# A change to a kernel

A Trainium2 kernel in raw Bass. Each change is traced through the code before it is run; then its result is given, and at the end why.

## The inputs

From the reference program:

~~~python
D_MODEL = 1024
BATCH = 1
SEQ = 256
DEPTH = 1
HEAD_DIM = 64
CONV_CH = 256
CONV_WIDTH = 31
N_Q_HEADS = 12
N_KV_HEADS = 4
Q_PER_KV = N_Q_HEADS // N_KV_HEADS
NSA_WIDTH = N_Q_HEADS * HEAD_DIM
MIX_WIDTH = CONV_CH + NSA_WIDTH
KV_WIDTH = N_KV_HEADS * HEAD_DIM
CMP_LEN = 32
CMP_STRIDE = 16
CMP_HIDDEN = 256
SEL_BLOCK = 64
SEL_TOPK = 8
WINDOW = 512
Q_BLOCK = 64
N_BRANCH = 3
FORCED_BONUS = 1000.0
D_FF = -(-8 * D_MODEL // (3 * 256)) * 256
IN_COLS = 2 * CONV_CH + NSA_WIDTH + 6 * KV_WIDTH + N_BRANCH * N_Q_HEADS
EPS = 1e-6
DEPTH_2 = 2
N_MIXERS = 2
N_RWKV_LAYERS = (DEPTH_2 + 1) // 2
N_DSA_LAYERS = DEPTH_2 // 2
N_META = 16
D_FF_2 = 2816
NORM_EPS = 1e-6
ROPE_DIM = HEAD_DIM // 4
ROPE_THETA = 500000.0
RWKV_HEADS = D_MODEL // HEAD_DIM
D_DECAY_LORA = 64
D_AAA_LORA = 64
D_GATE_LORA = 160
RWKV_LN_EPS = 64e-5
ATT_HEADS = D_MODEL // HEAD_DIM
ATT_KV_HEADS = 4
ATT_GROUP = ATT_HEADS // ATT_KV_HEADS
IDX_HEADS = 8
IDX_DIM = 64
TOPK_MAX = 256
Q_BLOCK_2 = 128
def setup_inputs(seed=0):
    out = dict(first_inputs(seed))
    for name, value in second_inputs(seed + 1).items():
        if name != "x":
            out[name + "_2"] = value
    return out
def setup_inputs(seed=0):
    import zlib
    import numpy as np
    out = dict(_drawn_inputs(seed))
    spreads = {}
    factors = {'conv_b': 3.152,
     'conv_ln_b': 4.774,
     'cmp_k_pe': 4.954,
     'rk_w1_2': 3.674,
     'rk_w2_2': 3.62,
     'rk_k_k_2': 3.376,
     'rk_lnx_g_2': 3.051,
     'rk_lnx_b_2': 2.901,
     'at_q_g_2': 8.0,
     'at_k_g_2': 8.0}
    for name, (base, spread) in spreads.items():
        noise = np.random.default_rng([zlib.crc32(name.encode()), seed]).standard_normal(out[name].shape)
        drawn = base * np.exp(spread * noise) if base else spread * noise
        out[name] = jnp.asarray(drawn.astype(out[name].dtype))
    for name, factor in factors.items():
        out[name] = (out[name] * factor).astype(out[name].dtype)
    return out
~~~

## The kernel

This version passes the check below. Parts that the changes do not touch are left out, as marked.

~~~python
from contextlib import ExitStack
import numpy as np
import concourse.bass as bass
from concourse import mybir
F32 = mybir.dt.float32
F32R = mybir.dt.float32r
ALU = mybir.AluOpType
ACT = mybir.ActivationFunctionType
AX = mybir.AxisListType
P = 128
T1 = 256
T2 = 272
NM = 16
KT = 8
DFF = 2816
MT = DFF // P
CS = (16, 128, 128)
C0 = (0, 16, 144)
NC = 3
KW = [a + b for a, b in zip(C0, CS)]
# ... lines 21 to 26 stand in the diff
WS = (55, 55, 54, 54, 54)
W0 = (0, 55, 110, 164, 218)
# ... lines 29 to 46 left out
def consts():
    groups = [([], {}), ([], {}), ([], {}), ([], {})]
    def put(g, name, a):
        parts, at = groups[g]
        a = np.asarray(a, np.float32)
        full = np.zeros((P, a.shape[1]), np.float32)
        full[:a.shape[0]] = a
        at[name] = sum(x.shape[1] for x in parts)
        parts.append(full)
# ... lines 56 to 73 left out
    put(2, "before", s6 < t6)
# ... lines 75 to 120 left out
    at, n = {}, 0
# ... lines 122 to 139 left out
def v3(ap, a):
    return ap.rearrange("p (a b) -> p a b", a=a)
# ... lines 142 to 155 left out
    def at(self, off, n, rows=P):
        return self.hi[0:rows, off:off + n], self.lo[0:rows, off:off + n]
def build(nc, out, wdram, cdram, pdram, xdram, mdram, CW, CAT, PAT, NPAR):
    with ExitStack() as ctx:
        def alloc(scope, name, n, dt=F32, side="left"):
            return scope.enter_context(nc.sbuf_tensor(name, [P, n], dt, side=side))
        def pair(scope, name, n, side="left"):
            return Pair(alloc(scope, name + "_hi", n, F32R, side), alloc(scope, name + "_lo", n, F32R, side))
        def sem(name):
            return ctx.enter_context(nc.semaphore(name))
# ... lines 166 to 172 left out
        whi = alloc(ctx, "w_hi", NSPL * CH, F32R)
        wlo = alloc(ctx, "w_lo", NSPL * CH, F32R)
# ... lines 175 to 207 left out
        PR, ftmp = [None] * 5, [None] * 5
        def ffn_memory(f):
            with ExitStack() as s:
                PR[f] = pair(s, f"f{f}_prod", MT * T2)
                ftmp[f] = v3(alloc(s, f"f{f}_tmp", 9 * T2)[:, :], 9)
        ffn_memory(0)
        ffn_memory(1)
        scX.close()
        sB, sE = ctx.enter_context(ExitStack()), ctx.enter_context(ExitStack())
        csg[2] = alloc(sB, "cs2", CW[2])
        with ExitStack() as sH:
# ... lines 219 to 232 left out
        sP = ctx.enter_context(ExitStack())
# ... lines 234 to 236 left out
        XS = [pair(sP, f"xs{i}", KT * T2) for i in range(2)]
        LP = pair(sP, "lora", 2 * T2)
# ... lines 239 to 242 left out
        sK = ctx.enter_context(ExitStack())
# ... lines 244 to 249 left out
        GB = [v4(alloc(sK, f"GB{z}", 1536)[:, :], 2, 4) for z in range(2)]
        with ExitStack() as sG:
            GB.append(v4(alloc(sG, "GB2", 1536)[:, :], 2, 4))
        gp_ = alloc(sK, "gp", 1536, F32R)
        GP = Pair(gp_[:, 0:2 * T2], gp_[:, 2 * T2:4 * T2])
        GK = [v4(alloc(sK, f"GK{z}", 1536)[:, :], 2, 4) for z in range(2)]
        gT = v3(hn_[:, 0:KT * T2], KT)
        sK.close()
        ysq, yrs = sq_, rs_
        sE.close()
# ... lines 260 to 266 stand in the diff
        KK = v3(alloc(sD, "KK", 2 * T2)[:, :], 2)
        QI = v3(alloc(sD, "QI", 4 * T2)[:, :], 4)
        KI = v3(alloc(sD, "KI", T2)[:, :], 1)
        Vt = v3(alloc(sD, "Vt", NC * 264)[:, :], NC)
        rsT2 = alloc(sD, "rsT2", NC)
        oT = v3(alloc(sD, "oT", KT * T2)[:, :], KT)
        rtmp = v3(alloc(sD, "rtmp", 4 * T2)[:, :], 4)
        sqr = v3(alloc(sD, "sqr", 3 * T2)[:, :], 3)
        f16 = alloc(sD, "f16", T2)
# ... lines 276 to 285 stand in the diff
        X3 = pair(ctx, "x3", KT * T2, "right")
        sD.close()
        ffn_memory(4)
        def con(g, name, n, rows=P):
            return csg[g][0:rows, CAT[g][name]:CAT[g][name] + n]
        def par(*key, i=0, rows=P, n=1):
            o = PAT[key] + i
            return pr[0:rows, o:o + n]
# ... lines 294 to 298 left out
        RT = con(3, "RT", P)
        bonus = con(1, "Bc", 360)
# ... lines 301 to 310 stand in the diff
            return v3(x[:, k, 0:112], 2)[:, :, off:off + 55], v3(x[:, k, 112:T2 + NW], 3)[:, :, off:off + 54]
        def masked(c, l):
# ... lines 313 to 317 left out
        def every_pair(ap):
            return ap.unsqueeze(1).unsqueeze(1).to_broadcast([P, 2, 4, ap.shape[-1]])
# ... lines 320 to 322 left out
            s = sR2[c][:, j // 2 * 2 + z, :]
            return v3(s[:, 0:4 * KW[c]], 4), s[:, 4 * KW[c]:4 * KW[c] + 4], s[:, 4 * KW[c] + 4:4 * KW[c] + 8]
# ... lines 325 to 330 stand in the diff
        banks = [Bank(psum[i], sem(f"s_bank{i}")) for i in range(8)]
        s_raw = [sem(f"s_raw{i}") for i in range(NRAW)]
        s_hi, s_lo = sem("s_hi"), sem("s_lo")
# ... lines 334 to 357 left out
        s_rope = sem("s_rope")
# ... lines 359 to 363 left out
        def tensor(pe):
            free = list(banks)
            raised, seen = Tally(), {"chunk": -1, "c": 0, "pos": 0}
# ... lines 367 to 371 left out
            def closed(b, name):
                b.n += 1
                taken[name] = (b.sem, b.n)
                where[name] = b.ap
                free.append(b)
            def tiles(name, key, rows, cols, kp=P, filled=False):
                at = []
                for k0 in rows:
                    for n0, w in cols:
                        if seen["pos"] + w > CH:
                            seen["c"], seen["pos"] = seen["c"] + 1, 0
                        at.append((seen["c"], seen["pos"], w))
                        plan.append((seen["c"], seen["pos"], key, k0, kp, (n0, w), w))
                        seen["pos"] += w
# ... lines 386 to 394 stand in the diff
                    pe.wait_ge(s_lo, c + 1)
                    seen["chunk"] = c
            def ends(i, name=None, chunk=None):
                i.then_inc(s_mm, raised.one())
                if name is not None:
                    done[name] = raised.n
                if chunk is not None:
                    ended[chunk] = raised.n
            def mm(o, lhsT, rhs, start=True, stop=True):
                return pe.matmul(o, lhsT, rhs, start=start, stop=stop)
            def mm3(o, lhs, rhs, start, stop):
                mm(o, lhs[0], rhs[0], start, False)
                mm(o, lhs[0], rhs[1], False, False)
                return mm(o, lhs[1], rhs[0], False, stop)
            def tr(o, a, n):
                return pe.transpose(o, a, ident[0:n, 0:n])
            def dense(name, X, T, kt, key, n0, nw, parts=None, kp=P, xo=0, halves=None):
                b = opened()
                for k, (c, end, w) in enumerate(tiles(name, key, range(0, kt * P, P), [(n0, nw)], kp)):
# ... lines 414 to 418 left out
                    i = mm3(b.ap[0:nw, 0:T], w, X.at(xo + k * T2, T, kp), k == 0, k == kt - 1)
# ... lines 420 to 422 left out
            def spread(name, src16, k):
                b = opened()
                ends(mm(b.ap[:, 0:src16.shape[-1]], ETH[:, k, :], src16), name)
                closed(b, name)
            def norm_sum(i, T):
                b = opened()
                pe.wait_ge(s_acc, 7 * i + 7)
                ends(mm(b.ap[:, 0:T], ones, sq_[:, 0:T]), ("norm", i))
                closed(b, ("norm", i))
            def feed_forward(f, X, T, w1, w2, parts, stat):
                for m in range(MT):
# ... lines 434 to 437 left out
                for n in range(KT):
                    dense(("down", f, n), PR[f], T, MT, w2, n * P, P, (s_pl, MT * f) if n == 0 else None)
# ... lines 440 to 743 left out
            def turned(c, l):
                b = opened()
                level_entered(c, l)
                for q in range(4):
                    i = pe.transpose(b.ap[:, q * 128:q * 128 + 128], DL[c % 2][:, 2 * q:2 * q + 2, :].rearrange("p a b -> p (a b)"), ident)
                ends(i, ("t", c, l))
                closed(b, ("t", c, l))
# ... lines 751 to 947 left out
            def scores2(j):
                c, g = pairs2[j]
                for k in range(4):
                    bb = [opened(), opened()]
                    if c == 2:
                        pe.wait_ge(s_rope, 5 + 2 + 2 * g + k + 1)
                    for z in range(2):
                        i = mm(bb[z].ap[:, 0:KW[c]], Q[64 * z:64 * z + 64, 2 * g + k, C0[c]:KW[c]], KK[64 * z:64 * z + 64, g // 2, 0:KW[c]])
                    ends(i, ("bs", j, k))
                    for z in range(2):
                        closed(bb[z], ("bs", j, k, z))
# ... lines 959 to 969 left out
            def outputs2(j):
# ... lines 971 to 974 left out
                for kc in range(c + 1):
                    for z in range(2):
                        pe.wait_ge(*taken["bt", j, z, kc])
                        i = mm(b.ap[64 * z:64 * z + 64, 0:512], Vt[0:CS[kc], kc, (g + z) * 64:(g + z) * 64 + 64], turned2(j, z, kc),
# ... lines 979 to 999 stand in the diff
            def key_sum(n):
# ... lines 1001 to 1003 left out
                ends(mm(bc["hs"].ap[0:16, 0:T2], EH[:, n, :], sqr[:, n, 0:T2], n == 0, n == 1), ("hs", n))
# ... lines 1005 to 1009 left out
            def query_sums(n):
# ... lines 1011 to 1014 left out
                for c in (1, 2):
                    i = mm(bc["hs"].ap[:, (c - 1) * 8 + m % 4 * 2:(c - 1) * 8 + m % 4 * 2 + 2],
                           sqr[:, n % 3, C0[c] - NM:C0[c] - NM + P], EH[:, 0, 0:2])
# ... lines 1018 to 1020 left out
            def turned(n):
                if n < 2:
# ... lines 1023 to 1029 stand in the diff
            key_sum(0)
            dense(("ix", 0), X2, T2, KT, "at_i", 0, P)
# ... lines 1032 to 1036 left out
            ends(i, "rsT2")
            closed(b, "rsT2")
# ... lines 1039 to 1048 stand in the diff
                xh, xl = X2.at(k * T2, T2)
                for c in range(NC):
                    s_, n = C0[c], CS[c]
                    i = mm3(bs[c].ap[0:n, 0:264], (xh[:, s_:s_ + n], xl[:, s_:s_ + n]), w, k == 0, k == KT - 1)
                if end:
                    ends(i, "vw" if k == KT - 1 else None, c_)
# ... lines 1055 to 1062 stand in the diff
                dense(("qk", n), X2, T1, KT, "at_qk", n * P, P, xo=NM)
                if n > 2:
                    turned(n - 1)
# ... lines 1066 to 1068 left out
                if n == 8:
                    scores2(0)
            turned(9)
            query_sums(9)
            weights2(0)
            scores2(1)
# ... lines 1075 to 1082 stand in the diff
            outputs2(3)
# ... lines 1084 to 1102 stand in the diff
                dst = sq_[:, 0:T] if k == 0 else sq_[:, (1 + k % 2) * T2:(1 + k % 2) * T2 + T]
                if k >= 3:
# ... lines 1105 to 1109 left out
                act.activation(dst, src, ACT.Square).then_inc(s_sqr, 1)
# ... lines 1111 to 1114 left out
            def feed_forward(f, T, name, following, before_down=None):
                for m in range(MT):
                    o = m % 3 * 3
                    t1, t2, t3 = (ftmp[f][:, o + z, 0:T] for z in range(3))
# ... lines 1119 to 1124 left out
                    act.wait_ge(s_t3, MT * f + m + 1)
                    act.activation(PR[f].at(m * T2, T)[0], t3, ACT.Copy).then_inc(s_ph, 1)
# ... lines 1127 to 1133 stand in the diff
                    act.wait_ge(*ready)
                    if n == 0:
                        act.wait_ge(s_mm, free)
                    act.activation(X.at(n * T2, T)[0], src[:, n, :], ACT.Copy, scale=par(*key, i=n)).then_inc(s_xh, 1)
# ... lines 1138 to 1140 left out
            for k in range(KT):
# ... lines 1142 to 1146 left out
                if k == 1:
                    upper(0)
# ... lines 1149 to 1287 left out
            def meta_part():
                act.wait_ge(s_mm, max(done["wo", KT - 1], done["up", 0, MT - 1]))
                act.wait_ge(s_meta, 16)
                for k in range(KT):
                    act.activation(X1.at(k * T2, NM)[0], h[:, k, 0:NM], ACT.Copy, scale=par("norm_g_2", 0, 0, i=k)).then_inc(s_jmh, 1)
                act.activation(v3(jq[:, 1, 0:NM * KT], KT), h[:, :, 0:NM], ACT.Square).then_inc(s_jms, 1)
            def joint(n):
                s = 1 + n % 2
                act.wait_ge(*taken["down", 0, n])
                if n == 0:
                    act.wait_ge(s_jrs, 1)
                act.activation(X1.at(n * T2 + NM, T1)[0], hx[:, n, :], ACT.Copy, scale=gains[n]).then_inc(s_xh, 1)
# ... lines 1300 to 1314 left out
            def second_down(n):
                act.wait_ge(*taken["down", 1, n])
# ... lines 1317 to 1320 left out
            act.wait_ge(*taken["down", 1, KT - 1])
# ... lines 1322 to 1409 left out
            def tokens(name, c):
# ... lines 1411 to 1415 left out
                dst = {"tv": by_half(tokV[c % 3]), "tk": GK[c % 2][:, :, :, 2 * n:2 * n + 64], "tb": GB[c % 3][:, :, :, 2 * n:2 * n + 64]}[name]
# ... lines 1417 to 1530 left out
            def behind(f, i, X, key):
                step = normed(i, X, key, h, T2, done["up", f, MT - 1])
                return lambda n: step(n, taken["down", f, n])
            feed_forward(2, T2, lambda: root({"slot": 1, "n": 3}, T2), behind(2, 4, X2, ("norm_g_2", 1, 0)))
            feed_forward(3, T2, lambda: root({"slot": 0, "n": 4}, T2), behind(3, 5, X2, ("norm_g_2", 1, 1)))
            idx = [(c, hh) for c in (2, 1) for hh in range(8)]
            def index(z):
                c, hh = idx[z]
# ... lines 1539 to 1542 left out
                took(("idx", z), act.activation(rel[0:nq, z % 4, 0:kw], psum_of("idx", z)[0:nq, 0:kw], ACT.Relu))
            jobs = [KK[:, i, :] for i in range(2)] + [Q[:, i, NM:T2] for i in range(8)]
            def projected(n):
                w = T2 if n < 2 else T1
                act.wait_ge(s_mm, done["qk", n])
                if n >= 3:
                    act.wait_ge(s_mm, done["hs", n - 3])
                act.activation(sqr[:, n % 3, 0:w], psum_of("qk", n)[:, 0:w], ACT.Square).then_inc(s_qq, 1)
                took(("qk", n), act.activation(jobs[n], psum_of("qk", n)[:, 0:w], ACT.Copy,
                                               scale=par("at_k_g_2" if n < 2 else "at_q_g_2", 0)))
# ... lines 1553 to 1571 stand in the diff
                n = CS[c]
                took(("vw", c), act.activation(Vt[0:n, c, :], psum_of("vw", c)[0:n, 0:264], ACT.Copy, scale=rsT2[0:n, c:c + 1]))
# ... lines 1574 to 1580 stand in the diff
                if n == 7:
                    query_root(0)
# ... lines 1583 to 1602 left out
            def rounded2(j, k0):
                act.wait_ge(*taken["bv", j])
                for k in range(k0, k0 + 4):
                    act.activation(X2.at(k * T2 + NM, T1)[0], oT[:, k, NM:T2], ACT.Copy).then_inc(s_xh, 1)
# ... lines 1607 to 1621 left out
            for n in range(KT):
                ahead(("ao", n))
                step(n, taken["ao", n])
            feed_forward(4, T1, lambda: root({"slot": 0, "n": 6}, T1), lambda n: None)
        def vector(dve):
            at, own = {"c": 0, "x": 0}, Tally()
            def lower(c):
# ... lines 1629 to 1640 stand in the diff
                at["x"] += 1
                dve.wait_ge(s_xh, at["x"])
                hi, lo = X.at(off, T)
                dve.scalar_tensor_tensor(out=lo, in0=src, scalar=col, in1=hi.bitcast(F32), op0=ALU.mult,
                                         op1=ALU.subtract).then_inc(s_xl, 1)
            def rest(X, k, src, T):
# ... lines 1647 to 1649 left out
                dve.tensor_tensor(lo, src, hi.bitcast(F32), ALU.subtract).then_inc(s_xl, 1)
# ... lines 1651 to 1664 left out
            def feed_forward(f, hv, T, factor, scale, following, between=None, before_down=None):
                for m in range(MT):
                    o = m % 3 * 3
                    t1, t2, t3 = (ftmp[f][:, o + z, 0:T] for z in range(3))
# ... lines 1669 to 1674 left out
                    if m >= 3:
                        dve.wait_ge(s_pl, MT * f + m - 2)
# ... lines 1677 to 1679 left out
                    dve.wait_ge(s_silu, MT * f + m + 1)
                    took(("up", f, m), dve.tensor_tensor(t1, psum_of("up", f, m)[:, 0:T], rs, ALU.mult))
                    if m:
                        product_rest(f, m - 1, T)
                product_rest(f, MT - 1, T)
# ... lines 1685 to 1691 stand in the diff
                        op1=ALU.add))
                    if n:
                        following(n - 1)
                following(KT - 1)
            def product_rest(f, m, T):
                t3 = ftmp[f][:, m % 3 * 3 + 2, 0:T]
                hi, lo = PR[f].at(m * T2, T)
                dve.wait_ge(s_ph, MT * f + m + 1)
                dve.tensor_tensor(lo, t3, hi.bitcast(F32), ALU.subtract).then_inc(s_pl, 1)
            dve.wait_ge(s_par, 16)
            for k in range(KT):
                if k == 2:
                    rest_scaled(X1, T2, hx[:, 1, :], par("attn_norm", 0, i=1), T1)
                    lower(0)
# ... lines 1706 to 1714 left out
            def scaled(dst, name, rs, scale=1.0):
                dve.wait_ge(s_mm, done[name])
                took(name, dve.scalar_tensor_tensor(out=dst, in0=psum_of(*name)[:, 0:T1], scalar=scale, in1=rs, op0=ALU.mult,
# ... lines 1718 to 1759 left out
            def window(j):
                dve.wait_ge(s_xph, j + 1)
                dve.tensor_tensor(XP[j].lo, XW[:, :], XP[j].hi.bitcast(F32), ALU.subtract).then_inc(s_xpl, 1)
# ... lines 1763 to 1795 left out
            for i in range(2):
                dve.wait_ge(*taken["mu"])
                dve.wait_ge(s_cv, used["n"] + 1)
                dve.tensor_tensor(acc[:, i, :], acc[:, i, :], mu, ALU.subtract).then_inc(s_dmu, 1)
# ... lines 1800 to 1805 left out
            for t in range(2):
# ... lines 1807 to 1821 left out
                dve.tensor_tensor(s3, s3, mx.unsqueeze(2).to_broadcast([P, 12, 15]), ALU.subtract).then_inc(s_cm, 1)
# ... lines 1823 to 1920 left out
            def before_joint():
                dve.tensor_tensor(gg, par("final_norm", n=8), par("norm_g_2", 0, 0, n=8), ALU.mult).then_inc(s_jrs, 1)
                for k in range(KT):
                    hi, lo = X1.at(k * T2, NM)
                    dve.wait_ge(s_jmh, k + 1)
                    dve.scalar_tensor_tensor(out=lo, in0=h[:, k, 0:NM], scalar=par("norm_g_2", 0, 0, i=k), in1=hi.bitcast(F32),
                                             op0=ALU.mult, op1=ALU.subtract).then_inc(s_jml, 1)
# ... lines 1928 to 1931 left out
            def joint_factors():
# ... lines 1933 to 1941 left out
                dve.tensor_tensor(x_, psum_of("joint2")[:, NM:T2], rs1, ALU.mult).then_inc(s_vec, own.one())
                dve.wait_ge(s_vec, own.n)
                dve.tensor_tensor(rs2[:, NM:T2], x_, rs1, ALU.mult).then_inc(s_vec, own.one())
# ... lines 1945 to 1951 left out
                dve.tensor_tensor(rs2[:, NM:T2], rs2[:, NM:T2], rs1, ALU.mult).then_inc(s_vec, own.one())
# ... lines 1953 to 1959 left out
            dve.wait_ge(*taken["down", 1, KT - 1])
# ... lines 1961 to 1964 left out
            def mixture(q, j, k):
# ... lines 1966 to 1973 left out
                if k % 2:
                    hi, lo = XS[XB[q]].at((k - 1) * T2, T2)
                    dve.wait_ge(s_mh, t)
                    dve.tensor_tensor(lo, xr[:, (t - 1) % 3, :], hi.bitcast(F32), ALU.subtract).then_inc(s_mlv, 1)
            def lora_rest(j):
                hi, lo = LP.at(j * T2, T2, 64)
                dve.wait_ge(s_lph, j + 1)
                dve.tensor_tensor(lo, lof[0:64, j * T2:j * T2 + T2], hi.bitcast(F32), ALU.subtract).then_inc(s_lpl, 1)
# ... lines 1982 to 2045 left out
            for j in range(2):
                hi, lo = GP.at(j * T2, T2)
                dve.wait_ge(s_gph, j + 1)
                dve.tensor_tensor(lo, gl[:, j * T2:j * T2 + T2], hi.bitcast(F32), ALU.subtract).then_inc(s_gpl, 1)
# ... lines 2050 to 2119 left out
            def gated_rest(j, z, t0, t1):
                ks = slice(4 * z, 4 * z + 4)
                dve.wait_ge(s_yh, 2 * j + z + 1)
                dve.tensor_tensor(v3(YP.lo[:, :], KT)[:, ks, t0:t1], rT[:, ks, t0:t1], v3(YP.hi[:, :], KT)[:, ks, t0:t1].bitcast(F32),
                                  ALU.subtract).then_inc(s_yl, 1)
# ... lines 2125 to 2201 left out
            feed_forward(3, h, T2, lambda: norm_factor(4, 0, T2), 0.5, normed(X2, ("norm_g_2", 1, 1), h, T2))
            def turned(m):
# ... lines 2204 to 2210 stand in the diff
                dve.wait_ge(s_mm, done["hs", 1])
                took(("hs", "keys"), dve.scalar_tensor_tensor(out=f, in0=psum_of("hs", "keys")[0:16, 0:T2], scalar=1.0 / 64,
# ... lines 2213 to 2223 left out
            def key_scaled(n):
                dve.wait_ge(s_mm, done["nr", n])
                dve.wait_ge(*taken["qk", n])
                took(("nr", n), dve.tensor_tensor(KK[:, n, :], KK[:, n, :], psum_of("nr", n)[:, 0:T2], ALU.mult))
# ... lines 2228 to 2233 left out
            def query_inverse(g):
                f = fq[:, g, :]
                dve.wait_ge(s_sca, 5 + g)
                dve.reciprocal(f, f).then_inc(s_vec, own.one())
                dve.wait_ge(s_vec, own.n)
# ... lines 2239 to 2252 stand in the diff
            took("rsT2", i)
            key_inverse()
# ... lines 2255 to 2278 stand in the diff
                nq, kw = CS[c], C0[c] + CS[c]
                rr, o, w_ = rel[0:nq, z % 4, 0:kw], scr[0:nq, c - 1, 0:kw], Vt[0:nq, c, 256 + hh:257 + hh]
                dve.wait_ge(*taken["idx", z])
                if hh == 0:
# ... lines 2283 to 2287 left out
                if hh == 7:
# ... lines 2289 to 2293 left out
            def rank(c, r):
                nq, kw = CS[c], C0[c] + CS[c]
                src = (scr if r == 0 else wk)[0:nq, c - 1, 0:kw]
                m8, w_ = t8[0:nq, c * 8:c * 8 + 8], wk[0:nq, c - 1, 0:kw]
# ... lines 2298 to 2303 left out
            def choose(c):
                nq, kw = CS[c], C0[c] + CS[c]
                th, cn = t8[0:nq, c * 8 + 7:c * 8 + 8], t8[0:nq, 24 + c:25 + c]
# ... lines 2307 to 2329 left out
            def scores2(j):
                c, g = pairs2[j]
                dve.wait_ge(s_bias, (1, 2)[c == 1])
                dve.wait_ge(s_fr2, 3 + g)
                for k in range(4):
                    dve.wait_ge(s_mm, done["bs", j, k])
                    for z in range(2):
                        o = (c - 1) * 8 + 2 * k + z
                        took(("bs", j, k, z), dve.scalar_tensor_tensor(
                            out=rows2(j, z)[0][:, k, :], in0=psum_of("bs", j, k, z)[:, 0:KW[c]], scalar=fq[:, g // 2, o:o + 1],
                            in1=bias[:, c - 1, 0:KW[c]],
                            op0=ALU.mult, op1=ALU.add))
                for z in range(2):
                    s, mx, sm = rows2(j, z)
                    dve.wait_ge(*taken["bs", j, 3, z])
                    dve.tensor_reduce(mx, s, AX.X, ALU.max, negate=True).then_inc(s_bmx, 1)
# ... lines 2346 to 2353 left out
            def rest2(k0):
                for k in range(k0, k0 + 4):
                    at["x"] += 1
                    dve.wait_ge(s_xh, at["x"])
                    hi, lo = X2.at(k * T2 + NM, T1)
                    dve.tensor_tensor(lo, oT[:, k, NM:T2], hi.bitcast(F32), ALU.subtract).then_inc(s_xl, 1)
# ... lines 2360 to 2366 stand in the diff
                    turned(4 + n)
                for z in range(4 * n - 4, min(4 * n, 16)):
# ... lines 2369 to 2380 left out
            turned(14)
# ... lines 2382 to 2389 left out
            scores2(1)
            scores2(2)
            sums2(1)
            scores2(3)
# ... lines 2394 to 2397 left out
            out_proj("ao", hx, T1, normed(X3, ("norm_g_2", 1, 2), hx, T1))
            feed_forward(4, hx, T1, lambda: norm_factor(6, 0, T1), 0.5, lambda k: None)
        def gpsimd(pool):
# ... lines 2401 to 2408 left out
            def products(f, T):
                for m in range(MT):
                    t1, t2, t3 = (ftmp[f][:, m % 3 * 3 + z, 0:T] for z in range(3))
                    pool.wait_ge(*taken["up", f, m])
                    if m >= 3:
                        pool.wait_ge(s_pl, MT * f + m - 2)
# ... lines 2415 to 2455 left out
            for k in range(1, KT):
# ... lines 2457 to 2464 left out
                pool.tensor_tensor(jq[:, 0, NM:T2], jq[:, 0, NM:T2], jq[:, s, 0:T1], ALU.add).then_inc(s_jacc, 1)
            products(1, T2)
            norm_adds(2, T2)
            pool.wait_ge(s_mm, done["down", 1, KT - 1])
# ... lines 2469 to 2471 left out
            for k in range(KT):
# ... lines 2473 to 2475 left out
                pool.tensor_tensor(xx[:, k, :], hn[:, k, 0:T2], xn[:, k, :], ALU.subtract).then_inc(s_xx, 1)
            for c in range(NW):
                pool.memset(Lc[:, :, LO[c]:LO[c] + 1], 1.0).then_inc(s_z, 1)
            def mixture_rest(q, k):
# ... lines 2480 to 2482 left out
                pool.tensor_tensor(lo, xr[:, t % 3, :], hi.bitcast(F32), ALU.subtract).then_inc(s_mlp, 1)
# ... lines 2484 to 2516 left out
            norm_adds(3, T2)
            products(2, T2)
# ... lines 2519 to 2526 stand in the diff
                pool.wait_ge(s_mm, done["rot", m])
                pool.wait_ge(s_con[3], 16)
                pool.tensor_tensor(dst, dst, cosF[:, o:T2], ALU.mult).then_inc(s_gps, own.one())
                pool.wait_ge(s_gps, own.n)
                pool.wait_ge(*taken["rot", m])
                pool.tensor_tensor(dst, dst, rtmp[:, m % 4, o:T2], ALU.add).then_inc(s_rope, 1)
# ... lines 2533 to 2536 left out
        def sync(sp):
            def fetch(c):
                if c >= NRAW:
                    sp.wait_ge(s_hi, c - NRAW + 1)
                    sp.wait_ge(s_lo, c - NRAW + 1)
                sp.dma_start(raw_at(c), wdram[c]).then_inc(s_raw[c % NRAW], 16)
# ... lines 2543 to 2548 left out
            fetch(2)
# ... lines 2550 to 2556 stand in the diff
                    sp.wait_ge(s_mm, done["down", 3, KT - 1])
                    sp.dma_start(csg[3][:, :], cdram[3]).then_inc(s_con[3], 16)
            for n in range(KT):
                sp.wait_ge(*taken["down", 4, n])
# ... lines 2561 to 2568 left out
    return plan, NCH
def arrange(inp, plan, n):
# ... lines 2571 to 2574 left out
    at = np.asarray(inp["at_w_in_2"])[0]
    wo = np.asarray(inp["w_out"])[0]
    ao = np.asarray(inp["at_w_o_2"])[0]
    w2k = np.asarray(inp["cmp_k_w2"])[0]
    src = {
# ... lines 2580 to 2589 left out
        "at_w_o_p": np.concatenate([ao[64 * i:64 * i + 64] for i in HO2], axis=0),
    }
    W = np.zeros((n, P, CH), np.float32)
    for c, off, key, k0, kp, (c0, cw), w in plan:
        if key not in src:
            src[key] = np.asarray(inp[key[0]])[key[1:]]
        W[c, 0:kp, off:off + w] = src[key][k0:k0 + kp, c0:c0 + cw]
    return W
def kernel(**inputs):
# ... lines 2599 to 2604 left out
    def declare(name, a):
        arrays[name] = np.ascontiguousarray(a)
        return nc.dram_tensor(name, arrays[name].shape, F32, kind="ExternalInput").ap()
# ... lines 2608 to 2611 left out
    md = declare("meta_dram", np.asarray(inputs["meta_2"]).T.reshape(KT, P, NM).transpose(1, 0, 2))
# ... lines 2613 to 2619 left out
~~~

## The check

Each version is built for the chip and then run in the instruction-level simulator with its race detector on. The run must end, and the outputs must be finite and agree with the reference within bounds. A version can fail by a data race, a semaphore race, a deadlock, NaN or inf, wrong values, a read of memory that it has not written, or a refusal by the build. The simulator fills memory that was never written with NaN and refuses most reads of bytes that still belong to an earlier tile. The race detector takes semaphore waits and drains, with what follows from them, as order. Queue order serves between TensorE's matmuls and transposes, except in the row-tile case below; on another engine it does not order a compute instruction's write after an earlier compute instruction's read, whatever the distance. It also counts as data races, when nothing orders them, two engines on one PSUM bank and 32-partition quadrant, reads included; two matmuls from different row tiles of one tiling mode into one bank and quadrant; and two Pool instructions in which different Q7 cores both read or both write the same 16 partitions, the cores being counted from each operand's start partition. A wait on an engine's compute instruction covers its earlier compute instructions. Most reads of SBUF or PSUM bytes last written under another tensor's name are refused, padding included.

## Change 1, to the kernel above

~~~diff
--- before.py
+++ after.py
@@ -21,6 +21,8 @@
 CH = 1024
 NRAW = 4
 NSPL = 4
+MORE = (342, 358)
+NMORE = 4
 NCH = 434
 BIG = 3.0e38
 KAPPA = float(np.exp(-0.5))
@@ -260,7 +262,11 @@
         X2 = pair(ctx, "x2", KT * T2, "right")
         sB.close()
         ffn_memory(2)
-        ffn_memory(3)
+        with ExitStack() as sF:
+            PR[3] = pair(sF, "f3_prod", MT * T2)
+            ftmp[3] = v3(alloc(sF, "f3_tmp", 9 * T2)[:, :], 9)
+            alloc(sF, "w_gap", 3072)
+            more = pair(sF, "w_more", NMORE * CH)
         sD = ctx.enter_context(ExitStack())
         csg[3] = alloc(sD, "cs3", CW[3])
         Q = v3(alloc(sD, "Q", KT * T2)[:, :], KT)
@@ -276,10 +282,10 @@
         fq = v3(alloc(sD, "fq", 32)[:, :], 2)
         rq2 = alloc(sD, "rq2", NC)
         bias, scr, wk = (v3(alloc(sD, n, 2 * T2)[:, :], 2) for n in ("bias", "scr", "wk"))
+        rel = v3(alloc(sD, "rel", 4 * T2)[:, :], 4)
+        t8 = alloc(sD, "t8", 32)
         sR2 = {c: v3(alloc(sD, f"sR2{c}", 4 * (4 * KW[c] + 8))[:, :], 4) for c in (2, 1)}
         pt2 = {c: v4(alloc(sD, f"pt2{c}", 2 * (c + 1) * 512)[:, :], 2, c + 1) for c in (2, 1)}
-        rel = v3(alloc(sD, "rel", 4 * T2)[:, :], 4)
-        t8 = alloc(sD, "t8", 32)
         sE2 = ctx.enter_context(ExitStack())
         eqb, gtb, csb = (v3(alloc(sE2, n, 2 * T2, side="right")[:, :], 2) for n in ("eqb", "gtb", "csb"))
         sE2.close()
@@ -301,10 +307,18 @@
         dist = con(1, "D", 512)
         def raw_at(c):
             return raw[:, c % NRAW * CH:(c % NRAW + 1) * CH]
-        def hi_at(c):
-            return whi[:, c % NSPL * CH:(c % NSPL + 1) * CH]
-        def lo_at(c):
-            return wlo[:, c % NSPL * CH:(c % NSPL + 1) * CH]
+        held, place, before = [-NSPL + z for z in range(NSPL)] + [-9 * NSPL + z for z in range(NMORE)], [], []
+        for c in range(NCH):
+            z = min(range(NSPL + NMORE if MORE[0] <= c < MORE[1] else NSPL), key=lambda z: held[z])
+            place.append(z)
+            before.append(held[z])
+            held[z] = c
+        def split(c, o, n, rows=P):
+            z = place[c]
+            if z >= NSPL:
+                return more.at((z - NSPL) * CH + o, n, rows)
+            o += z * CH
+            return whi[0:rows, o:o + n], wlo[0:rows, o:o + n]
         def by_chunk(x, k, off=None):
             if off is None:
                 return v3(x[:, k, 0:110], 2), v3(x[:, k, 110:T2], 3)
@@ -325,6 +339,9 @@
         def turned2(j, z, kc):
             return pt2[pairs2[j][0]][0:CS[kc], z, kc, :]
         id2 = con(2, "id", 64)
+        turning = [KI[:, 0, :], QI[:, 0, NM:T2], QI[:, 1, NM:T2], KK[:, 0, :], KK[:, 1, :], QI[:, 2, NM:T2], QI[:, 3, NM:T2]]
+        turning += [Q[:, i, NM:T2] for i in range(8)]
+        INDEXED = (0, 1, 2, 5, 6)
         s_mm = sem("s_mm")
         done, ended, taken, where, last_chunk = {}, {}, {}, {}, {}
         plan = []
@@ -386,9 +403,8 @@
                 last_chunk[name] = at[-1][0]
                 out_ = []
                 for j, (c, o, w) in enumerate(at):
-                    o += c % NSPL * CH
                     ends = j + 1 == len(at) or at[j + 1][0] != c
-                    out_.append((c, ends, (whi[0:P if filled else kp, o:o + w], wlo[0:P if filled else kp, o:o + w])))
+                    out_.append((c, ends, split(c, o, w, P if filled else kp)))
                 return out_
             def weights(c):
                 if c > seen["chunk"]:
@@ -979,21 +995,20 @@
                                kc == 0, kc == c)
                 ends(i, ("bv", j))
                 closed(b, ("bv", j))
-            jobs = [KK[:, i, :] for i in range(2)] + [Q[:, i, NM:T2] for i in range(8)]
             idx = [(c, hh) for c in (2, 1) for hh in range(8)]
-            def rotated(name, dst):
+            def rotated(m):
                 b = opened()
-                ends(mm(b.ap[:, 0:dst.shape[-1]], RT, dst), name)
-                closed(b, name)
+                ends(mm(b.ap[:, 0:turning[m].shape[-1]], RT, turning[m]), ("rot", m))
+                closed(b, ("rot", m))
             def index_turned(n):
                 pe.wait_ge(*taken["ix", n])
-                rotated(("rot", n), KI[:, 0, :] if n == 0 else QI[:, n - 1, NM:T2])
+                rotated(INDEXED[n])
             def index(z):
                 c, hh = idx[z]
                 nq, kw, hf = CS[c], C0[c] + CS[c], hh % 2
                 b = opened()
                 if z < 8:
-                    pe.wait_ge(s_rope, 2 + hh // 2)
+                    pe.wait_ge(s_rope, INDEXED[1 + hh // 2] + 1)
                 ends(mm(b.ap[0:nq, 0:kw], QI[64 * hf:64 * hf + 64, hh // 2, C0[c]:kw], KI[64 * hf:64 * hf + 64, 0, 0:kw]),
                      ("idx", z))
                 closed(b, ("idx", z))
@@ -1023,7 +1038,7 @@
                     pe.wait_ge(*taken["nr", n])
                 else:
                     pe.wait_ge(*taken["qk", n])
-                rotated(("rot", 5 + n), jobs[n])
+                rotated(3 + n if n < 2 else 5 + n)
             dense(("qk", 0), X2, T2, KT, "at_qk", 0, P, (s_xl, 48))
             norm_sum(5, T2)
             dense(("qk", 1), X2, T2, KT, "at_qk", P, P)
@@ -1039,10 +1054,17 @@
             pe.wait_ge(s_con[3], 16)
             for n in range(1, 5):
                 dense(("ix", n), X2, T1, KT, "at_i", n * P, P, xo=NM)
-                index_turned(n - 1)
                 if n == 3:
+                    index_turned(2)
+                if n < 3:
+                    index_turned(n - 1)
+                if n == 2:
                     scaled(0)
                     scaled(1)
+                if n == 3:
+                    turned(0)
+                    turned(1)
+            index_turned(3)
             bs = [opened() for _ in range(NC)]
             for k, (c_, end, w) in enumerate(tiles("vw", "at_vw", range(0, KT * P, P), [(0, 264)])):
                 weights(c_)
@@ -1055,8 +1077,6 @@
             for c in range(NC):
                 closed(bs[c], ("vw", c))
             index_turned(4)
-            turned(0)
-            turned(1)
             for z in range(4):
                 index(z)
             for n in range(2, 10):
@@ -1075,8 +1095,8 @@
             outputs2(0)
             scores2(2)
             weights2(1)
+            scores2(3)
             outputs2(1)
-            scores2(3)
             weights2(2)
             outputs2(2)
             weights2(3)
@@ -1084,19 +1104,20 @@
             for n in range(KT):
                 dense(("ao", n), X2, T1, KT, "at_w_o_p", n * P, P, (s_xl, 56) if n == 0 else None, xo=NM)
             feed_forward(4, X3, T1, ("ffn_w_in_2", 1, 1), ("ffn_w_out_2", 1, 1), (s_xl, 64), lambda: norm_sum(6, T1))
-            assert seen["c"] + 1 == NCH, seen
+            assert last_chunk["down", 3, KT - 1] + 1 == MORE[0] and MORE[1] <= last_chunk["qk", 9] and seen["c"] + 1 == NCH
         def scalar(act):
             at, own = {"c": 0}, Tally()
             def upper(c):
                 while at["c"] <= min(c, NCH - 1):
                     n = at["c"]
                     act.wait_ge(s_raw[n % NRAW], 16 * (n // NRAW + 1))
-                    if n >= NSPL:
-                        act.wait_ge(s_mm, ended[n - NSPL])
-                    act.activation(hi_at(n), raw_at(n), ACT.Copy).then_inc(s_hi, 1)
+                    if before[n] >= 0:
+                        act.wait_ge(s_mm, ended[before[n]])
+                    act.activation(split(n, 0, CH)[0], raw_at(n), ACT.Copy).then_inc(s_hi, 1)
                     at["c"] += 1
-            def ahead(name):
-                upper(last_chunk[name] + 3)
+            def ahead(name, more=0):
+                c = last_chunk[name] + 3
+                upper(max(c, min(c + more, MORE[1] - 1)))
             def took(name, i):
                 i.then_inc(taken[name][0], 1)
             def square(i, k, src, T):
@@ -1127,7 +1148,7 @@
                 if before_down is not None:
                     before_down()
                 for n in range(KT):
-                    ahead(("down", f, n))
+                    ahead(("down", f, n), max(0, n - 3) if f == 3 else 0)
                     following(n)
             def normed(i, X, key, src, T, free, first=None):
                 def step(n, ready):
@@ -1553,19 +1574,19 @@
             def query_root(g):
                 act.wait_ge(*taken["hs", "queries", g])
                 act.activation(fq[:, g, :], fq[:, g, :], ACT.Sqrt).then_inc(s_sca, own.one())
-            ahead(("qk", 0))
+            ahead(("qk", 0), NMORE)
             projected(0)
             root({"slot": 1, "n": 5}, T2)
-            ahead(("qk", 1))
+            ahead(("qk", 1), NMORE)
             projected(1)
-            ahead(("ix", 0))
+            ahead(("ix", 0), NMORE)
             act.wait_ge(s_fs, 1)
             act.activation(f16[0:16, 0:T2], f16[0:16, 0:T2], ACT.Sqrt).then_inc(s_sca, own.one())
             for n in range(1, 5):
-                ahead(("ix", n))
+                ahead(("ix", n), NMORE)
                 act.wait_ge(s_mm, done["ix", n])
                 took(("ix", n), act.activation(QI[:, n - 1, NM:T2], psum_of("ix", n)[:, 0:T1], ACT.Copy))
-            ahead("vw")
+            ahead("vw", NMORE)
             act.wait_ge(s_mm, done["vw"])
             act.wait_ge(*taken["rsT2"])
             for c in range(NC):
@@ -1574,7 +1595,7 @@
             for z in range(4):
                 index(z)
             for n in range(2, 10):
-                ahead(("qk", n))
+                ahead(("qk", n), NMORE)
                 projected(n)
                 for z in range(4 * n - 4, min(4 * n, 16)):
                     index(z)
@@ -1629,12 +1650,13 @@
                 while at["c"] <= min(c, NCH - 1):
                     n = at["c"]
                     dve.wait_ge(s_hi, n + 1)
-                    if n >= NSPL:
-                        dve.wait_ge(s_mm, ended[n - NSPL])
-                    dve.tensor_tensor(lo_at(n), raw_at(n), hi_at(n).bitcast(F32), ALU.subtract).then_inc(s_lo, 1)
+                    if before[n] >= 0:
+                        dve.wait_ge(s_mm, ended[before[n]])
+                    dve.tensor_tensor(split(n, 0, CH)[1], raw_at(n), split(n, 0, CH)[0].bitcast(F32), ALU.subtract).then_inc(s_lo, 1)
                     at["c"] += 1
-            def ahead(name):
-                lower(last_chunk[name] + 2)
+            def ahead(name, more=0):
+                c = last_chunk[name] + 2
+                lower(max(c, min(c + more, MORE[1] - 1)))
             def took(name, i):
                 i.then_inc(taken[name][0], 1)
             def rest_scaled(X, off, src, col, T):
@@ -1685,7 +1707,7 @@
                 if before_down is not None:
                     before_down()
                 for n in range(KT):
-                    ahead(("down", f, n))
+                    ahead(("down", f, n), max(0, n - 3) if f == 3 else 0)
                     dve.wait_ge(s_mm, done["down", f, n])
                     took(("down", f, n), dve.scalar_tensor_tensor(
                         out=hv[:, n, :], in0=psum_of("down", f, n)[:, 0:T], scalar=scale, in1=hv[:, n, :], op0=ALU.mult,
@@ -2204,7 +2226,7 @@
                 dve.wait_ge(s_mm, done["rot", m])
                 if m >= 4:
                     dve.wait_ge(s_rope, m - 3)
-                o = NM if 0 < m < 5 or m >= 7 else 0
+                o = T2 - turning[m].shape[-1]
                 took(("rot", m), dve.tensor_tensor(rtmp[:, m % 4, o:T2], psum_of("rot", m)[:, 0:T2 - o], sinF[:, o:T2], ALU.mult))
             def key_factor():
                 f = f16[0:16, 0:T2]
@@ -2239,14 +2261,14 @@
                 for c in (1, 2):
                     f = fq[:, g, (c - 1) * 8:c * 8]
                     dve.tensor_scalar(f, f, rsT2[:, c:c + 1], 0.125, ALU.mult, ALU.mult).then_inc(s_fr2, 1)
-            ahead(("qk", 0))
+            ahead(("qk", 0), NMORE)
             rs = norm_factor(5, 1, T2)
-            ahead(("qk", 1))
-            ahead(("ix", 0))
+            ahead(("qk", 1), NMORE)
+            ahead(("ix", 0), NMORE)
             dve.wait_ge(s_mm, done["ix", 0])
             took(("ix", 0), dve.tensor_tensor(KI[:, 0, :], psum_of("ix", 0)[:, 0:T2], rs, ALU.mult))
             key_factor()
-            ahead(("ix", 1))
+            ahead(("ix", 1), NMORE)
             dve.wait_ge(s_mm, done["rsT2"])
             for c in range(NC):
                 i = dve.tensor_copy(rsT2[0:CS[c], c:c + 1], psum_of("rsT2")[0:CS[c], c * P:c * P + 1])
@@ -2255,24 +2277,25 @@
             dve.wait_ge(*taken["rsT2"])
             dve.scalar_tensor_tensor(out=rq2[:, 1:3], in0=rsT2[:, 1:3], scalar=1.0 / 64, in1=rsT2[:, 1:3], op0=ALU.mult,
                                      op1=ALU.mult).then_inc(s_vec, own.one())
-            ahead(("ix", 2))
+            ahead(("ix", 2), NMORE)
             dve.wait_ge(s_con[3], 16)
             turned(0)
-            ahead(("ix", 3))
+            ahead(("ix", 3), NMORE)
             turned(1)
-            ahead(("ix", 4))
-            turned(2)
             key_scaled(0)
             key_scaled(1)
-            ahead("vw")
+            ahead(("ix", 4), NMORE)
+            turned(2)
             turned(3)
+            turned(4)
+            turned(5)
+            ahead("vw", NMORE)
             for c in range(NC):
                 n = CS[c]
                 dve.wait_ge(*taken["vw", c])
                 dve.tensor_scalar(Vt[0:n, c, 256:264], Vt[0:n, c, 256:264], rsT2[0:n, c:c + 1], float(8 ** -0.5 * 64 ** -0.5),
                                   ALU.mult, ALU.mult).then_inc(s_vw, 1)
-            for m in (4, 5, 6):
-                turned(m)
+            turned(6)
             idx = [(c, hh) for c in (2, 1) for hh in range(8)]
             def index(z):
                 c, hh = idx[z]
@@ -2360,7 +2383,7 @@
             for z in range(4):
                 index(z)
             for n in range(2, 10):
-                ahead(("qk", n))
+                ahead(("qk", n), NMORE)
                 if n == 9:
                     scores2(0)
                 if n > 2:
@@ -2519,8 +2542,6 @@
             norm_adds(4, T2)
             products(3, T2)
             norm_adds(5, T2)
-            turning = [KI[:, 0, :]] + [QI[:, i, NM:T2] for i in range(4)] + [KK[:, i, :] for i in range(2)]
-            turning += [Q[:, i, NM:T2] for i in range(8)]
             def turn(m):
                 dst = turning[m]
                 o = T2 - dst.shape[-1]
@@ -2550,7 +2571,7 @@
             fetch(3)
             sp.dma_start(h[:, :, 0:NM], mdram).then_inc(s_meta, 16)
             sp.dma_start(csg[1][:, :], cdram[1]).then_inc(s_con[1], 16)
-            third = last_chunk["down", 3, KT - 1] + 6
+            third = last_chunk["down", 3, KT - 1] + NMORE + 3
             for c in range(NRAW, NCH):
                 fetch(c)
                 if c == third:
~~~

### Trace

1. Hunks in order.
- Constants: `MORE = (342, 358)`, `NMORE = 4`.
- `ffn_memory(3)` inlined under sF, then `w_gap` (3072 words) and the pair `w_more` (2 x 4096 words).
- `rel` and `t8` move ahead of `sR2` and `pt2`.
- `hi_at`/`lo_at` become `place`, `before` and `split`.
- `turning` hoisted and reordered: KI, QI0, QI1, KK0, KK1, QI2, QI3, then Q; `INDEXED`.
- `tiles` uses `split`.
- PE: rotations renumbered, `scaled` and key rotations earlier, `scores2(3)` ahead of `outputs2(1)`, new assert.
- Scalar and vector: waits through `before[n]`, longer lookahead.
- Vector: `o` from the shape, reordered `turned`.
- Pool: list removed. Sync: `third` from +6 to +7.

2. Chunk numbers. A 1024-row, 128-column dense fills 8 x 128 = 1024 words, one chunk; a down takes 2.75 chunks, eight take 22. With 342 beginning clean: qk0 342, qk1 343, ix0 344, ix1..4 345..348. vw packs three 264s per chunk: 349, 350, and 351 to position 528. qk n then takes three tiles in 349+n and five in 350+n, so qk9 ends in 359 at 640. ao adds 8, the last feed-forward 44 + 22: the end is 359.625 + 74 = 433.625, hence 434 chunks, matching `NCH`. `MORE[1] <= last_chunk["qk", 9]` is 358 <= 359. The assert holds.

3. Slots. At 342 the main slots hold 338..341 and the extra ones -36..-33. So 342..345 go to slots 4..7, 346..349 to the main ones (before 338..341), 350..353 to slots 4..7 (before 342..345), 354..357 to main (before 346..349), and 358 takes the main slot holding 354. The extra slots are last used by 353, read by qk3 and qk4.

4. Are the first writes of `more` ordered after older owners? `before[342..345]` is negative, so no chunk wait. The extra slots begin at 11968 + 2448 + 3072 = 17488 words past the base of sF, beyond both halves of feed-forward 2 and 3. The older owners are RWKV-time tensors. Chunk 342 is converted by Scalar at down n=6: `last_chunk` is 339, so 339 + 3 + 3 = 345. By then Scalar has waited for `taken["down", 3, 5]`, behind feed-forwards 2 and 3, whose residual comes from all of RWKV. That orders it.

5. Do sD tensors meet live extra slots? Before `sR2` the words sum, after cs3, to 9227 + 32 + 3 + 1632 + 1088 + 32 = 12014. They stay under 17488 while `CW[3]` is at most about 5460; its value is left out, but it holds tables such as RT, cos and sin. `sR2` and `pt2` may overlap `more`. Their first writer is Vector `scores2(0)`, after `dve.wait_ge(s_mm, done["bs", j, k])`. PE issues those scores at n == 8, after the last matmul on chunk 353. Vector's own earlier reads of extra hi are covered too: they raised `s_lo`, on which PE waited. `pt2` is later still.

6. Could the right-side `eqb`, `gtb`, `csb` meet `more`? `more` ends at 25680; sD ends at about 23860 + `CW[3]` and is live with the three. From about 1820 constant words up the overlap is excluded; below that it depends on unseen free room. The space total cannot be formed either. No fault follows from printed lines.

7. Deadlock in down 3. Lookahead extra is n-3. At n=4: `last_chunk` 333, Scalar goes to 337, waiting for `ended[333]`, which lies in down 5's first tiles; PE gets there with chunks already converted and a bank of its own. At n=5: 336 + 3 + 2 = 341, before 337, inside down 6; Vector's `lower(337)` needs only 333 ended. At n=7: Scalar to 348, before 340, within down 7. The old n=7 went to 344, also waiting on 340.
Raw buffers: fetch(348) needs hi and lo of 344. Vector at n=6 reaches 339 + 2 + 3 = 344, so it is met. `third` = 341 + 7 = 348 puts the wait on `done["down", 3, KT - 1]` after fetch(348), the furthest chunk that Scalar's lookahead takes before it waits for that down. With the old +6, 348 would lie behind that wait. Vector at n=7 reaches 347. No cycle.

8. Attention lookahead. qk0: Scalar 349 (before 341), Vector 348. qk1: 350 (342), 349. ix0: 351 (343), 350. ix1: 352 (344), 351. ix2: 353 (345), 352. ix3: 354 (346), 353. ix4: 355 (347), 354. Each predecessor ends in a dense already reachable. At vw: Scalar to 357, before 349, the first vw chunk. PE finishes it from hi 349 and lo 349, present since qk1, after rotation 5, which needs `taken["ix", 3]`, already given. Raw 357 needs lo 353, given at ix3. Closed. At qk5 the usual formula resumes: 358 waits for 354, ending in qk5.

9. Rotations. PE order: rot0 after ix1; rot1 after ix2, then `scaled`; rot2, rot3, rot4 after ix3; rot5 after ix4; rot6 after vw. Vector: turned 0, 1, then `key_scaled` 0 and 1, which PE's `turned(0)` and `turned(1)` wait for through `taken["nr", n]`, then 2, 3, 4, 5, and 6. `scaled` at n=2 needs the key inverse, which Vector makes before `turned(0)`. turned(4) needs rope 1, turned(5) rope 2, turned(6) rope 3: all from rotations earlier on PE. `rtmp` slot m%4 keeps `s_rope >= m - 3`.
Index waits are INDEXED[1]+1 = 2, then 3, 6, 7, exactly the ropes of QI0..QI3. The offset T2 - width gives 0 for KI and KK, NM elsewhere. Pool's loop is left out; its list has 15 entries as before.

10. Banks. Opens around vw run: nr0, nr1, ix3, rot2, rot3, rot4, ix4, rot5, then three for vw, reusing those of nr0, nr1 and ix3 if banks rotate in turn, all taken without vw. The `scores2(3)` move: its banks need bt1 taken, which the old order also needed before `scores2(3)` through `outputs2(1)`. Its rows lie in `sR2` slots j//2*2+z, unused by j = 0 and 1. `pt2` of pair 1 is not rewritten by scores. No new cycle.

11. Names and operands. `ahead`'s parameter `more` shadows the pair only there; `split` uses the outer one. `before` as a list would matter only if an unseen line used that name; the printed uses are strings. The extra slots are F32R like `whi`, and the bitcast stays legal.

12. Weighing: the riskiest access is `sR2`/`pt2` over the extra slots, closed by the wait on `done["bs", j, k]` after chunk 353. The remaining doubt is space and the unseen `CW[3]`. No fault was found on printed lines; a pass is expected.

Verdict before the run: it passes the check (chance of passing: 82 in 100).

### Result

The version passed the check. It also gave the right result on a Trainium2 chip.

## Why change 1 passed

A near version read memory that it had not written, or went out of bounds:

~~~text
RuntimeError: Attempt to read data for sbuf tensor w_more_hi (id: 113) accessed memory that's potentially conflicting with
  - sR21 (line 163, 
~~~

From that version to this one (the hunks that bear on the fault; 11 others are left out):

~~~diff
--- before.py
+++ after.py
@@ -22,5 +22,5 @@
 NRAW = 4
 NSPL = 4
-MORE = (342, 360)
+MORE = (342, 358)
 NMORE = 4
 NCH = 434
@@ -1098,5 +1105,5 @@
                 dense(("ao", n), X2, T1, KT, "at_w_o_p", n * P, P, (s_xl, 56) if n == 0 else None, xo=NM)
             feed_forward(4, X3, T1, ("ffn_w_in_2", 1, 1), ("ffn_w_out_2", 1, 1), (s_xl, 64), lambda: norm_sum(6, T1))
-            assert (last_chunk["down", 3, KT - 1] + 1, last_chunk["ao", 0], seen["c"] + 1) == MORE + (NCH,)
+            assert last_chunk["down", 3, KT - 1] + 1 == MORE[0] and MORE[1] <= last_chunk["qk", 9] and seen["c"] + 1 == NCH
         def scalar(act):
             at, own = {"c": 0}, Tally()
~~~

The place most easily broken is the reuse of the extra slots' bytes by `sR2`. Counted from the base that sF and sD share, `w_more_hi` starts at word 17488, and `sR21` spans about 16400 + `CW[3]` to 18740 + `CW[3]`. The two therefore meet for moderate sizes of the unprinted `CW[3]`.

`MORE = (342, 358)` keeps them apart in time. Chunks 350 to 353 are the last in slots 4 to 7, and 353 is last read in qk4. Chunk 358 then replaces 354 in a main slot. `scores2(0)` is issued on PE at `n == 8`, and Vector writes the rows only after `dve.wait_ge(s_mm, done["bs", j, k])`.

The near version had `MORE = (342, 360)`. There 358 takes slot 4 (after 350) and 359 takes slot 5 (after 351). Chunk 358 is read by qk8 and qk9, and 359 by qk9 and ao0. The reads of qk9 and ao0 come after the issue of `scores2(0)`; that of qk8 comes before it. Its run stopped on a read of `w_more_hi` conflicting with `sR21`, which is that overlap. The message does not name the instruction. `pairs2` is left out, but in `scores2` only `c == 2` waits for `s_rope`, so `scores2(0)` likely writes `sR22`, and `sR21` is first written for `scores2(1)`, which PE issues after qk9. The refused read is then likely that of chunk 359 in the first ao. The deciding rule comes from the check: most reads of bytes last written under another tensor's name are refused, as this one was. The near version was not run on a chip.

The trace in hindsight. The forecast was right. Steps 3 and 5 decided it: 353 is the last chunk in an extra slot, it is read by qk3 and qk4, and the wait on `done["bs", j, k]` stands behind the scores issued at n == 8. Recounted: 12014 words before `sR2`, 17488 for the start of `more`, 25680 for its end, third = 348, and 434 chunks all hold. Step 4 (owners before sF), step 6 (right-side tensors and `CW[3]`) and step 10 (order of banks, pairs of `pt2`) rested on left-out lines. The result settles the doubts of steps 6 and 12 about space and `CW[3]`.

To carry over. When weight buffers borrow memory that later tensors reuse, list the last chunk placed there and the last matmul that reads it. Then check that the first write under the new name waits for something after that matmul.
